# Row-by-row loading of the A operands for the first two products of the down projection

A Trainium2 kernel in raw Bass, reviewed for correctness before it was run.

## The reference

~~~python
import math
import jax, jax.numpy as jnp
from jax import lax
import numpy as np
D_MODEL = 1024
BATCH = 1
SEQ = 1024
DEPTH = 1
N_MEM = 256
HEAD_DIM = 64
N_DIL_HEADS = 8
N_FOX_HEADS = 8
DIL_WIDTH = N_DIL_HEADS * HEAD_DIM
FOX_WIDTH = N_FOX_HEADS * HEAD_DIM
MIX_WIDTH = DIL_WIDTH + FOX_WIDTH
IN_WIDTH = 3 * DIL_WIDTH + 3 * FOX_WIDTH + N_FOX_HEADS
DIL_CONFIGS = ((128, 1), (512, 4), (2048, 16))
BLOCK = 128
N_XATTN_HEADS = 4
XATTN_HEAD_DIM = D_MODEL // N_XATTN_HEADS
D_FF = 4 * D_MODEL
EPS = 1e-6
NEG = -1e30
kernel_name = "hybrid_dilated_fox_block"
def _rmsnorm(x, g):
    x32 = x.astype(jnp.float32)
    y = x32 * lax.rsqrt(jnp.mean(x32 * x32, axis=-1, keepdims=True) + EPS) * g.astype(jnp.float32)
    return y.astype(x.dtype)
def _alibi_slopes(n):
    return 2.0 ** (-(jnp.arange(1, n + 1, dtype=jnp.float32) * (8.0 / n)))
def _dilated_branch(q, k, v, slopes, window, dilation):
    B, S, H, Dh = q.shape
    span = dilation * BLOCK
    s_pad = -(-S // span) * span
    pad = ((0, 0), (0, s_pad - S), (0, 0), (0, 0))
    q, k, v = (jnp.pad(a, pad) for a in (q, k, v))
    L = s_pad // dilation
    nb = L // BLOCK
    def to_res(a):
        return a.reshape(B, L, dilation, H, Dh).transpose(0, 2, 1, 3, 4).reshape(B, dilation, nb, BLOCK, H, Dh)
    def with_prev(a):
        prev = jnp.pad(a, ((0, 0), (0, 0), (1, 0), (0, 0), (0, 0), (0, 0)))[:, :, :-1]
        return jnp.concatenate([prev, a], axis=3)
    qr = to_res(q)
    kb = with_prev(to_res(k))
    vb = with_prev(to_res(v))
    steps = window // dilation
    qi = jnp.arange(BLOCK)[:, None]
    kj = jnp.arange(2 * BLOCK)[None, :]
    delta = qi + BLOCK - kj
    blk = jnp.arange(nb)[:, None, None]
    valid = (delta >= 0) & (delta <= steps) & ((blk > 0) | (kj >= BLOCK))
    dist = (delta * dilation).astype(jnp.float32)
    bias = jnp.where(valid[:, None], -slopes[None, :, None, None] * dist[None, None], NEG)
    scale = 1.0 / math.sqrt(Dh)
    s = jnp.einsum('brnqhd,brnkhd->brnhqk', qr, kb).astype(jnp.float32) * scale + bias[None, None]
    lse = jax.nn.logsumexp(s, axis=-1)
    p = jnp.exp(s - lse[..., None])
    o = jnp.einsum('brnhqk,brnkhd->brnqhd', p, vb.astype(jnp.float32))
    o = o.reshape(B, dilation, L, H, Dh).transpose(0, 2, 1, 3, 4).reshape(B, s_pad, H, Dh)[:, :S]
    lse = lse.transpose(0, 1, 2, 4, 3).reshape(B, dilation, L, H).transpose(0, 2, 1, 3).reshape(B, s_pad, H)[:, :S]
    return o, lse
def _dilated_attention(q, k, v):
    slopes = _alibi_slopes(q.shape[2])
    outs, lses = [], []
    for window, dilation in DIL_CONFIGS:
        o, lse = _dilated_branch(q, k, v, slopes, window, dilation)
        outs.append(o)
        lses.append(lse)
    w = jax.nn.softmax(jnp.stack(lses, axis=0), axis=0)
    o = jnp.sum(w[..., None] * jnp.stack(outs, axis=0), axis=0)
    return o.astype(q.dtype)
def _forgetting_attention(q, k, v, log_f):
    B, S, H, Dh = q.shape
    nb = S // BLOCK
    c = jnp.cumsum(log_f, axis=1).transpose(0, 2, 1)
    qb = q.reshape(B, nb, BLOCK, H, Dh).transpose(1, 0, 2, 3, 4)
    cq = c.reshape(B, H, nb, BLOCK).transpose(2, 0, 1, 3)
    kpos = jnp.arange(S)
    scale = 1.0 / math.sqrt(Dh)
    def one_block(args):
        qblk, cblk, n = args
        s = jnp.einsum('bqhd,bkhd->bhqk', qblk, k).astype(jnp.float32) * scale
        s = s + (cblk[..., :, None] - c[:, :, None, :])
        qpos = n * BLOCK + jnp.arange(BLOCK)
        s = jnp.where((kpos[None, :] <= qpos[:, None])[None, None], s, NEG)
        p = jax.nn.softmax(s, axis=-1)
        return jnp.einsum('bhqk,bkhd->bqhd', p.astype(v.dtype), v)
    o = lax.map(one_block, (qb, cq, jnp.arange(nb)))
    return o.transpose(1, 0, 2, 3, 4).reshape(B, S, H, Dh)
def _hybrid_mixer(h, w_in, b_forget, w_out):
    B, S, _ = h.shape
    z = h @ w_in
    o0 = 3 * DIL_WIDTH
    o1 = o0 + 3 * FOX_WIDTH
    qa, ka, va = jnp.split(z[..., :o0], 3, axis=-1)
    qf, kf, vf = jnp.split(z[..., o0:o1], 3, axis=-1)
    gate = z[..., o1:]
    shp_a = (B, S, N_DIL_HEADS, HEAD_DIM)
    shp_f = (B, S, N_FOX_HEADS, HEAD_DIM)
    ya = _dilated_attention(qa.reshape(shp_a), ka.reshape(shp_a), va.reshape(shp_a))
    log_f = jax.nn.log_sigmoid(gate.astype(jnp.float32) + b_forget.astype(jnp.float32))
    yf = _forgetting_attention(qf.reshape(shp_f), kf.reshape(shp_f), vf.reshape(shp_f), log_f)
    y = jnp.concatenate([ya.reshape(B, S, DIL_WIDTH), yf.reshape(B, S, FOX_WIDTH).astype(ya.dtype)], axis=-1)
    return y @ w_out
def _cross_attention(h, m, w_xq, w_xk, w_xv, w_xo):
    B, S, _ = h.shape
    M = m.shape[1]
    q = (h @ w_xq).reshape(B, S, N_XATTN_HEADS, XATTN_HEAD_DIM)
    k = (m @ w_xk).reshape(B, M, N_XATTN_HEADS, XATTN_HEAD_DIM)
    v = (m @ w_xv).reshape(B, M, N_XATTN_HEADS, XATTN_HEAD_DIM)
    s = jnp.einsum('bqhd,bkhd->bhqk', q, k).astype(jnp.float32) / math.sqrt(XATTN_HEAD_DIM)
    p = jax.nn.softmax(s, axis=-1)
    o = jnp.einsum('bhqk,bkhd->bqhd', p.astype(v.dtype), v).reshape(B, S, N_XATTN_HEADS * XATTN_HEAD_DIM)
    return o @ w_xo
def _sq_relu_mlp(h, w_up, w_down):
    a = jax.nn.relu(h @ w_up)
    return (a * a) @ w_down
def setup_inputs(seed: int = 0) -> dict:
    key = jax.random.key(seed)
    ks = jax.random.split(key, 16)
    f32 = jnp.float32
    def w(k, shape):
        return jax.random.normal(k, shape, f32) * shape[0] ** -0.5
    def gain(k):
        return 1.0 + 0.05 * jax.random.normal(k, (D_MODEL,), f32)
    return {
        "x": jax.random.normal(ks[0], (BATCH, SEQ, D_MODEL), f32),
        "mem": jax.random.normal(ks[1], (BATCH, N_MEM, D_MODEL), f32),
        "g_mix": gain(ks[2]),
        "w_in": w(ks[3], (D_MODEL, IN_WIDTH)),
        "b_forget": 0.1 * jax.random.normal(ks[4], (N_FOX_HEADS,), f32),
        "w_out": w(ks[5], (MIX_WIDTH, D_MODEL)),
        "g_xattn": gain(ks[6]),
        "g_mem": gain(ks[7]),
        "w_xq": w(ks[8], (D_MODEL, N_XATTN_HEADS * XATTN_HEAD_DIM)),
        "w_xk": w(ks[9], (D_MODEL, N_XATTN_HEADS * XATTN_HEAD_DIM)),
        "w_xv": w(ks[10], (D_MODEL, N_XATTN_HEADS * XATTN_HEAD_DIM)),
        "w_xo": w(ks[11], (N_XATTN_HEADS * XATTN_HEAD_DIM, D_MODEL)),
        "g_mlp": gain(ks[12]),
        "w_up": w(ks[13], (D_MODEL, D_FF)),
        "w_down": w(ks[14], (D_FF, D_MODEL)),
        "g_final": gain(ks[15]),
    }
def reference(x, mem, g_mix, w_in, b_forget, w_out, g_xattn, g_mem, w_xq, w_xk, w_xv, w_xo,
              g_mlp, w_up, w_down, g_final):
    m = _rmsnorm(mem, g_mem)
    for _ in range(DEPTH):
        x = x + _hybrid_mixer(_rmsnorm(x, g_mix), w_in, b_forget, w_out)
        x = x + _cross_attention(_rmsnorm(x, g_xattn), m, w_xq, w_xk, w_xv, w_xo)
        x = x + _sq_relu_mlp(_rmsnorm(x, g_mlp), w_up, w_down)
    return _rmsnorm(x, g_final)
_drawn_inputs = setup_inputs
def setup_inputs(seed=0):
    import zlib
    import numpy as np
    out = dict(_drawn_inputs(seed))
    spreads = {}
    factors = {'b_forget': 2.707, 'g_xattn': 8.0, 'g_mem': 7.854, 'g_mlp': 6.335}
    for name, (base, spread) in spreads.items():
        noise = np.random.default_rng([zlib.crc32(name.encode()), seed]).standard_normal(out[name].shape)
        drawn = base * np.exp(spread * noise) if base else spread * noise
        out[name] = __import__('jax').numpy.asarray(drawn.astype(out[name].dtype))
    for name, factor in factors.items():
        out[name] = (out[name] * factor).astype(out[name].dtype)
    return out
~~~

## The kernel before

This version passed the check below.

Parts that the change does not touch are left out, as marked.

~~~python
import math
from contextlib import ExitStack
import numpy as np
import concourse.bass as bass
from concourse import mybir
P = 128
T = 1024
D = 1024
KT = D // P
TT = T // P
HALF = 512
N_MEM = 256
MT = N_MEM // P
HEAD = 64
PAIRS = 8
STEPS = 16
X_HEADS = 4
D_FF = 4096
GROUPS = D_FF // HALF
EPS = 1e-6
NEG = -1e30
DILATIONS = ((128, 1), (512, 4), (2048, 16))
GATE_COL = 6 * PAIRS // 2 * P
KB = 1024
V_, Q_, K_, GATE_ = range(4)
PAIR_TILES = ((V_, 0), (V_, 1), (Q_, 0), (K_, 0), (Q_, 1), (K_, 1))
FIRST_TILES = ((V_, 0), (Q_, 0), (K_, 0), (GATE_, 0), (GATE_, 1), (V_, 1), (Q_, 1), (K_, 1))
PRODUCTS = 3 * KT
KEY_BLOCKS = (1, 2, 3, 8, 1, 8, 2, 7, 4, 7, 3, 6, 4, 6, 5, 5)
LAST_BLOCKS = (1, 2, 1, 2, 3, 4, 3, 4, 6, 8, 7, 8, 7, 6, 5, 5)
S_BLOCKS = 11
FULL, SHORT, LAST_PAIR = range(3)
# ... lines 33 to 92 left out
X_HEAD = [("B", 3), ("W", 0), ("S", 0), ("W", 1), ("N", 0), ("S", 1), ("W", 2), ("N", 1), ("W", 3),
          ("T", 0), ("T", 1), ("S", 2)]
X_TAIL = [("N", 7), ("X", 5), ("T", 7), ("B", 4), ("B", 5), ("X", 6), ("B", 6), ("X", 7), ("B", 7),
# ... lines 96 to 102 left out
RAW_USED = [0, 0, 0, 0, 1, 0, 1, 0] + [m % 2 + (2 if m // 2 in (6, 8, 10, 12) else 0) for m in range(8, 72)]
Y_STEPS = (7, 8, 9, 10, 11, 12, 13, 14)
Y_PRODUCTS = 3 * (PAIRS - 1)
EARLY_PRODUCTS = 6
SHORT_PRODUCTS = 4 * PRODUCTS + 11
OWN_STEPS = 5
VT_STEPS = {FULL: (8, 10), SHORT: (10, 12), LAST_PAIR: ()}
def hybrid_layer(nc, x, mem, g_mix, w_in, b_forget, w_out, g_xattn, g_mem, w_xq, w_xk, w_xv, w_xo,
                 g_mlp, w_up, w_down, g_final, ident_c, masks_c, bias_c, out):
    f32, f32r = mybir.dt.float32, mybir.dt.float32r
    ALU, ACT, AX = mybir.AluOpType, mybir.ActivationFunctionType, mybir.AxisListType
# ... lines 114 to 120 left out
    op_rows = nc.dram_tensor("op_rows", (D_FF // 256, 7, 2, P, HALF), f32).ap()
    bias_rows = nc.dram_tensor("bias_rows", (2 * PAIRS, 8, T), f32).ap()
# ... lines 123 to 127 left out
    X = at("X", [P, TT, D], f32, 64)
# ... lines 129 to 152 left out
    V = [at(f"V{a}", [P, TT, P], f32, kb) for a, kb in enumerate((198, 118))]
    vT = at("vT", [P, T], f32, 114)
    S = at("S", [P, S_BLOCKS * P], f32, 202)
# ... lines 156 to 158 left out
    MASK_COL = D - 2 * P
# ... lines 160 to 187 left out
    a_lo = [at(f"a_lo{i}", [P, HALF], f32r, 160 + 4 * i) for i in range(7)]
    early, late = slice(0, HALF), slice(HALF, T)
    def quarter_at(name, dt, kb):
        return at(name, [P, 4, HALF], dt, kb)[:]
# ... lines 192 to 194 left out
    SB, shared = quarter_at("qSB", f32, 98), quarter_at("shared", f32, 194)
    opA = [(act_hi[:, 0:4, early], act_hi[:, 4:8, early]), (act_lo[:, 0:4, early], act_lo[:, 4:8, early]),
           (act_hi[:, 0:4, late], act_hi[:, 4:8, late])]
    opB = [(quarter_at(f"opB{i}_hi", f32r, kb), quarter_at(f"opB{i}_lo", f32r, kb + 8)) for i, kb in enumerate((134, 106))]
    f_hn = [at(f"f_hn{i}", [P, D], f32, 150 + 4 * i) for i in range(4)]
    f_gain = at("f_gain", [P, D], f32, 130)
    f_sq = at("f_sq", [P, D], f32, 166)
    with ExitStack() as ctx:
        def sem(name):
            return ctx.enter_context(nc.semaphore(name))
        psS = [ctx.enter_context(nc.psum_tensor(f"psS{i}", [P, 1024], f32)) for i in range(2)]
        psG = [ctx.enter_context(nc.psum_tensor(f"psG{i}", [P, HALF], f32)) for i in range(2)]
        psO = ctx.enter_context(nc.psum_tensor("psO", [P, 2, HALF], f32))
# ... lines 208 to 236 left out
        qk_hi = sem("qk_hi")
        raw_gate = sem("raw_gate")
        max_gate = sem("max_gate")
        max_done = sem("max_done")
        exp_done = sem("exp_done")
        inv_done = sem("inv_done")
        tr_done = sem("tr_done")
        pT_done = sem("pT_done")
        pv_done = sem("pv_done")
        o_out = sem("o_out")
        yt_done = sem("yt_done")
        y_hi = sem("y_hi")
        y_lo = sem("y_lo")
        n_sq = sem("n_sq")
        n_var = sem("n_var")
        n_std = sem("n_std")
        n_chain = sem("n_chain")
        n_hn = sem("n_hn")
        n_tr = sem("n_tr")
        n_hi = sem("n_hi")
        n_lo = sem("n_lo")
        sx_done = sem("sx_done")
        sx_max = sem("sx_max")
        sx_neg = sem("sx_neg")
        sx_exp = sem("sx_exp")
        sx_inv = sem("sx_inv")
        sx_norm = sem("sx_norm")
        sx_tr = sem("sx_tr")
        sx_hi = sem("sx_hi")
        sx_lo = sem("sx_lo")
        hi_out = sem("hi_out")
        up_out = sem("up_out")
        a_made = sem("a_made")
        a_hi_done = sem("a_hi_done")
        a_lo_done = sem("a_lo_done")
        op_stored = [sem(f"op_stored{i}") for i in range(7)]
        op_loaded = [sem(f"op_loaded{i}") for i in range(3)]
        quarter_loaded = {name: sem(f"{name}_loaded") for name in ("B11", "B12", "B21", "B22")}
        sums_made = sem("sums_made")
        op_hi = sem("op_hi")
        op_done = sem("op_done")
        part_done = sem("part_done")
        part_out = sem("part_out")
        shared_set = sem("shared_set")
        shared_made = sem("shared_made")
        out_stored = [sem(f"out_stored{i}") for i in range(4)]
        PRO_TILES = len(FIRST_TILES)
        B_TILES = PRO_TILES + 7 * len(PAIR_TILES)
        def S_of(kind, u):
            n = keys_of(kind)[u % STEPS]
            if kind == LAST_PAIR:
                return (S, S_odd)[u % 2][:, 0:n * P]
            first = 0 if u % 2 == 0 else S_BLOCKS - n
            return S[:, first * P:(first + n) * P]
        QK_COUNT = {j: n + 1 for n, j in enumerate(j for j, (chunk, _) in enumerate(PAIR_TILES) if chunk != V_)}
        LAST = len(PAIR_TILES) - 1
        SPLIT_AT = {FULL: {("T", 2): 1, ("PV", 6): 2, ("PV", 13): 3}, SHORT: {("T", 2): 1, ("PV", 9): 2}, LAST_PAIR: {}}
        B_BLOCKS = 3 * PAIRS
        def body_tile(p, j):
            return p * len(PAIR_TILES) + (PRO_TILES + j + 1)
        def pair_slot(par, chunk):
            return (3 * (1 - par) + chunk) % 2
        OUT_SLOTS = (3, 4, 5, 6, 0, 1, 2, 7)
        X_SLOTS = (3, 4)
        XO_SLOTS = (10, 11, 2, None, 6, 7, 8, 9)
        VW_SLOTS = (4, 10, 11, 2, 5, 6, 7, 8)
        MLP_SLOTS = (3, 4, 2, 1)
        LAST_COL = (PAIRS - 1) * P
        Y_PARTS = 2 * TT + 2
        OUT_STEPS = (1, 4, 7, 10)
        def raw_of(m):
            return RAW_USED[m], RAW_USED[:m + 1].count(RAW_USED[m])
        N_M, N_C, N_X, N_F = TT, TT + MT, 2 * TT + MT, 3 * TT + MT
        C_OUT, C_XK, C_XV, C_XQ, C_XO, C_MLP = 0, 8, 16, 24, 32, 40
        G_OUT = B_TILES
        G_XK = G_OUT + 2 * TT
        G_XV = G_XK + KT
        G_XQ = G_XV + KT
        G_VW = (G_XQ + 2 * KT, G_XQ + 3 * KT + TT)
        G_XO = (G_VW[0] + KT, G_VW[1] + KT)
        G_MLP = G_XO[1] + TT
        def wo_block(m):
            if XO_SLOTS[m] is None:
                return act_hi[:, 0:2, late], act_lo[:, 0:2, late]
            return rows(w_hi[XO_SLOTS[m]]), rows(w_lo[XO_SLOTS[m]])
        def rows(r):
            return r[:].rearrange("p (k n) -> p k n", n=HALF)
        def vw_bank(half, n):
            banks = (psO[:, 0, :], psO[:, 1, :], psG[0][:], psG[1][:])
            return banks[(n + 2 * half) % 4]
        def vw_tile(a, m, c):
            return a[VW_SLOTS[m]][:, c * HALF:(c + 1) * HALF]
        MADE = {"A11": 1, "A12": 2, "A21": 3, "S3": 4, "A22": 5, "S1": 6, "S2": 7, "S4": 8}
        OPS = ("A11", "A12", "S3", "A22", "S1", "S2", "S4")
        QUADS = D_FF // 256
        OWN_SLOTS = (MLP_SLOTS[0:2], MLP_SLOTS[2:4])
        def a_tile(name):
            return a_sq[("A11", "A12", "A21", "A22").index(name)] if name[0] == "A" else a_sum[int(name[1]) - 1]
        DOWN = (("A11", "B11", ((0, 0),)), ("A12", "B21", ((0, 0),)), ("S1", "T1", ((1, 1), (0, 1))), ("S2", "T2", ()),
                ("S4", "B22", ((0, 1),)), ("S3", "T3", ()), ("A22", "T4", ((1, 0),)))
        DOWN_GROUPS = D_FF // T
        N_PARTS = DOWN_GROUPS * len(DOWN)
        LAST_ORDER = (0, 3, 5, 2, 4, 1, 6)
        def part_kind(n):
            g, i = divmod(n, 7)
            return g, LAST_ORDER[i] if g == DOWN_GROUPS - 1 else i
        def sums_count(g, name):
            order = ("T1", "T2", "T3", "T4") if g == DOWN_GROUPS - 1 else ("T1", "T2", "T4", "T3")
            return 4 * g + order.index(name) + 1
        def b_source(g, name):
            late_sum = B11 if g == DOWN_GROUPS - 1 else SB
            return {"B11": B11, "B21": B21, "B22": B22, "T1": SB, "T2": late_sum, "T4": late_sum, "T3": B12}[name]
        def part_bank(n, s):
            low = (psS[0][:, 0:HALF], psS[0][:, HALF:T], psS[1][:, 0:HALF], psS[1][:, HALF:T])
            high = (psG[0][:], psG[1][:], psO[:, 0, :], psO[:, 1, :])
            return (low, high)[n % 2][s]
        def x_part(i, j, s):
            return X[:, 4 * i + s, j * HALF:(j + 1) * HALF]
        def y_part(e):
            if e < 2 * TT:
                t, part = divmod(e, 2)
                n = 4 - part
                return psG[part][:, 0:n * P].rearrange("p (k t) -> p k t", t=P), slice(4 * part, 4 * part + n), slice(t * P, (t + 1) * P)
            i = e - 2 * TT
            return psS[i][:, 0:HALF], PAIRS - 1, slice(i * HALF, (i + 1) * HALF)
        block = ctx.enter_context(nc.Block())
        def pair_cols(w, p, j):
            c = (p // 4) * 3 * HALF + {V_: 2, Q_: 0, K_: 1}[j] * HALF + (p % 4) * P
            return w[:, :, c:c + P]
        @block.sync
        def _(sp):
            def gain(i, dst, g):
                sp.dma_start(dst[:], g.rearrange("(a d) -> a d", a=1).to_broadcast([P, D])).then_inc(gain_loaded[i], 16)
            def raw_pair(p, j, col=None):
                src = w_in_k[:, :, bass.ds(col, P)] if col is not None else pair_cols(w_in_k, p, j)
                if not isinstance(p, int) or 3 * p + j:
                    sp.wait_ge(lo_done, p * 3 + j)
                    sp.sem_inc(raw_gate, 1)
                sp.dma_start(raw[0][:].rearrange("p (k n) -> p k n", n=P), src).then_inc(rawB, 16)
            def bias(heads, par):
                for h, head in enumerate(heads):
                    for side, dst in ((0, qb_), (1, klb)):
                        rows4 = bias_rows[bass.ds(head, 1), 4 * side:4 * side + 4, :].rearrange("o r n -> (o r) n")
# ... lines 380 to 409 left out
            for i in range(2):
                cols_i = slice(MASK_COL + i * P, MASK_COL + (i + 1) * P)
                sp.dma_start(X[:, :, cols_i], masks_c[3 * i].rearrange("p (b k) -> p b k", k=P)).then_inc(mask_loaded, 16)
            for j in range(2):
# ... lines 414 to 442 left out
                    before = max([n for n in range(m) if raw_of(n)[0] == raw_of(m)[0]], default=-1)
                    sp.wait_ge(lo_done, B_BLOCKS + before + 1)
                sp.dma_start(rows(raw[raw_of(m)[0]]), two_rows(w_out_k, m // 4, m % 4)).then_inc(rawC[raw_of(m)[0]], 16)
            for m in range(4):
                out_block(m)
            for t in range(TT):
                sp.wait_ge(yt_done, 2 * t + 2)
                sp.dma_start(X[:, t, 0:LAST_COL], x_t[t][:, 0:LAST_COL]).then_inc(x_loaded[t], 16)
            out_block(5)
            out_block(4)
            for i in range(2):
                sp.wait_ge(yt_done, 2 * TT + i + 1)
                for t in range(4 * i, 4 * i + 4):
                    sp.dma_start(X[:, t, LAST_COL:D], x_t[t][:, LAST_COL:D]).then_inc(x_rest[i], 16)
            gain(2, m_gain, g_mem)
            sp.dma_start(m_in[:], mem_t[0]).then_inc(m_loaded[0], 16)
            out_block(6)
            out_block(7)
            gain(1, c_gain, g_xattn)
            sp.wait_ge(n_hn, N_M + 1)
            sp.dma_start(m_in[:], mem_t[1]).then_inc(m_loaded[1], 16)
            for first, w in ((C_XK, w_xk_k), (C_XV, w_xv_k), (C_XQ, w_xq_k)):
                for n in range(KT):
                    x_block(first + n, w[:, :, n * P:(n + 1) * P])
            for m in range(8):
                raw_block(C_XO + m, m % 2, two_rows(w_xo_k, m // 4, m % 4), rows)
            sp.wait_ge(sx_tr, TT)
            gain(3, x_gain, g_mlp)
            with sp.Fori(0, DOWN_GROUPS) as g:
                for kk in range(4):
                    for i in range(2):
                        raw_block(g * 8 + (C_MLP + 2 * kk + i), i, w_up_k[:, :, bass.ds(g * T + (i * HALF + kk * P), P)], cols)
            def op_load(n):
                g, kind = part_kind(n)
                i = OPS.index(DOWN[kind][0])
                sp.wait_ge(op_stored[i], 32 * 4 * (g + 1))
                for part in range(2):
                    src = op_rows[4 * g:4 * g + 4, i, part, :, :].rearrange("k p n -> p k n")
                    sp.dma_start(opA[n % 3][part].bitcast(f32), src).then_inc(op_loaded[n % 3], 16)
            def w_quarter(name, dst, g, ff, half):
                rows = w_down[g * T + ff * HALF:g * T + (ff + 1) * HALF, half * HALF:(half + 1) * HALF]
                sp.dma_start(dst, rows.rearrange("(k p) n -> p k n", p=P)).then_inc(quarter_loaded[name], 16)
            sp.wait_ge(tile_done, G_MLP + 4)
            w_quarter("B11", B11, 0, 0, 0)
            gain(4, f_gain, g_final)
            sp.wait_ge(lo_done, B_BLOCKS + C_MLP + 2 * QUADS)
            w_quarter("B21", B21, 0, 1, 0)
            sp.wait_ge(tile_done, G_MLP + 4 * QUADS - 2)
            op_load(0)
            op_load(1)
            sp.wait_ge(tile_done, G_MLP + 4 * QUADS)
            w_quarter("B12", B12, 0, 0, 1)
            w_quarter("B22", B22, 0, 1, 1)
            op_load(2)
            for n in range(N_PARTS - 3):
                g, pos = divmod(n, 7)
                sp.wait_ge(part_done, 4 * (n + 1))
                op_load(n + 3)
                if g + 1 < DOWN_GROUPS:
                    if pos == 0:
                        sp.wait_ge(sums_made, sums_count(g, "T1"))
                        sp.wait_ge(op_done, 7 * g + 1)
                        w_quarter("B11", B11, g + 1, 0, 0)
                    elif pos == 3:
                        sp.wait_ge(sums_made, sums_count(g, "T3"))
                        sp.wait_ge(op_done, 7 * g + 5)
                        w_quarter("B21", B21, g + 1, 1, 0)
                        w_quarter("B22", B22, g + 1, 1, 1)
                    elif pos == 4:
                        sp.wait_ge(op_done, 7 * g + 6)
                        w_quarter("B12", B12, g + 1, 0, 1)
            for t in range(TT):
                sp.wait_ge(n_hn, N_F + t + 1)
# ... lines 516 to 519 left out
        def _(pool):
            with pool.Fori(0, QUADS) as q:
                for i in range(7):
                    pool.wait_ge(a_lo_done, q * 7 + (i + 1))
                    for part, src in enumerate((a_hi[i], a_lo[i])):
                        dst = op_rows[bass.ds(q, 1), i, part, :, :].rearrange("o p n -> (o p) n")
                        pool.dma_start(dst, src[:].bitcast(f32)).then_inc(op_stored[i], 16)
        @block.tensor
        def _(pe):
            def split_products(dst, parts, last_inc=None):
                n = len(parts)
                for k, (sh, sl, mh, ml) in enumerate(parts):
                    nc.tensor.matmul(dst, sh, mh, start=(k == 0), stop=False)
                    nc.tensor.matmul(dst, sh, ml, start=False, stop=False)
                    mm = nc.tensor.matmul(dst, sl, mh, start=False, stop=(k == n - 1))
                return mm
            def col_block(slot_hi, slot_lo, k):
                return slot_hi[:, k * P:(k + 1) * P], slot_lo[:, k * P:(k + 1) * P]
            def proj(j, chunk, half, r0, r1, slots):
                for r in range(r0, r1):
                    k, part = divmod(r, 3)
                    hi, lo = col_block(*slots[chunk], k)
                    mh = act_hi[:, k, half * HALF:(half + 1) * HALF]
                    ml = act_lo[:, k, half * HALF:(half + 1) * HALF]
                    a, b = ((hi, mh), (hi, ml), (lo, mh))[part]
                    mm = nc.tensor.matmul(psG[j % 2][:], a, b, start=(r == 0), stop=(r == 23))
                    if r == 23:
                        mm.then_inc(tile_done, 1)
            def scores(par, h, qb, u):
                n = (qb + 1) * P
                rows_q = slice(qb * P, (qb + 1) * P)
                for c in range(0, n, HALF):
                    dst = psS[u % 2][:, c:min(n, c + HALF)]
                    keys = slice(c, min(n, c + HALF))
                    nc.tensor.matmul(dst, qhl[par][h][:, rows_q], khh[par][h][:, keys], start=True, stop=False)
                    mm = nc.tensor.matmul(dst, qb_[par][h][:, rows_q], klb[par][h][:, keys], start=False, stop=True)
                mm.then_inc(qk_done, 1)
            def v_transposes(i, region):
                for b in range(4):
                    c = (4 * i + b) * P
                    mm = nc.tensor.transpose(psS[region][:, HALF + b * P:HALF + (b + 1) * P], vT[:, c:c + P], ident[:])
                mm.then_inc(vt_done, 1)
            def norm_tr(n, src):
                pe.wait_ge(n_hn, n + 1)
                if n >= 2:
                    pe.wait_ge(n_lo, n - 1)
                for k in range(KT):
                    mm = nc.tensor.transpose(psS[n % 2][:, k * P:(k + 1) * P], src[:, k * P:(k + 1) * P], ident[:])
                mm.then_inc(n_tr, 1)
            pe.wait_ge(consts_loaded, 16)
            for t in range(TT // 2 - 1):
                norm_tr(t, a_hn[t % 2])
            def first_tile(part):
                tok = slice(part * 256, (part + 1) * 256)
                mm = split_products(psG[0][:, tok], [(*col_block(w_hi[0], w_lo[0], k), act_hi[:, k, tok], act_lo[:, k, tok]) for k in range(KT)])
                if part:
                    mm.then_inc(tile_done, 1)
            pe.wait_ge(lo_done, 1)
            pe.wait_ge(n_lo, 2)
# ... lines 579 to 617 left out
            def pair_pe(p, par, which):
                has_next = which != LAST_PAIR
                for ev in pair_steps(which):
                    kind, u = ev[0], ev[1]
                    h, qb = step_of(which, u)
                    if kind == "T":
                        pe.wait_ge(exp_done, p * 16 + (u + 1))
                        for b in range(qb + 1):
                            mm = nc.tensor.transpose(psS[u % 2][:, b * P:(b + 1) * P], S_of(which, u)[:, b * P:(b + 1) * P], ident[:])
                        mm.then_inc(tr_done, 1)
                    elif kind == "QK":
                        if u >= 2:
# ... lines 630 to 642 left out
                    elif kind == "Y":
# ... lines 644 to 649 left out
                        for b in range(4 - part):
                            k = 4 * part + b
                            mm = nc.tensor.transpose(psG[part][:, b * P:(b + 1) * P], X[:, t, k * P:(k + 1) * P], ident[:])
                        mm.then_inc(yt_done, 1)
                    elif kind == "P":
                        early_products(*ev[1:])
# ... lines 656 to 670 left out
                    elif kind == "PV":
# ... lines 672 to 676 left out
                        for b in range(qb + 1):
                            mm = nc.tensor.matmul(psO[:, u % 2, 0:HEAD], pT[:, b * P:(b + 1) * P],
                                                  V[par][:, b, h * HEAD:(h + 1) * HEAD], start=(b == 0), stop=(b == qb))
                        mm.then_inc(pv_done, 1)
            def bias_count(p, par):
                if isinstance(p, int):
# ... lines 683 to 705 left out
            def last_y_transposes(i):
                pe.wait_ge(o_out, PAIRS * STEPS - (STEPS // 2, 0)[i])
                pe.wait_ge(pT_done, PAIRS * STEPS - 1 + i)
                for b in range(4):
                    mm = nc.tensor.transpose(psS[i][:, b * P:(b + 1) * P], X[:, 4 * i + b, LAST_COL:D], ident[:])
                mm.then_inc(yt_done, 1)
            last_y_transposes(0)
            early_products(0, EARLY_PRODUCTS, Y_PRODUCTS)
            early_products(1, 0, Y_PRODUCTS)
            last_y_transposes(1)
            for t in range(TT):
# ... lines 717 to 722 left out
                for r in range(Y_PRODUCTS if t < 2 else 0, PRODUCTS):
                    mm = out_product(t, r)
                mm.then_inc(tile_done, 1)
            def before_out(half, t):
                if t == 1:
# ... lines 728 to 759 left out
            def vw_products(m):
# ... lines 761 to 763 left out
                for c in range(MT):
                    n = MT * h + c
                    mem_c = slice(c * P, (c + 1) * P)
                    if half and n < 2:
                        pe.wait_ge(tile_out, G_VW[1] + n - 1)
# ... lines 769 to 772 left out
            def x_products(t, half):
                pe.wait_ge(tile_out, G_XO[half] + t - 1)
                if not half:
                    pe.wait_ge(sx_lo, t + 1)
                tok = slice(t * P, (t + 1) * P)
                for k in range(KT):
                    if t == 0:
                        pe.wait_ge(tile_out, G_VW[half] + k + 1)
                    m, c = 4 * half + k // 2, k % 2
                    dst = psG[t % 2][:]
                    nc.tensor.matmul(dst, act_hi[:, k, tok], vw_tile(w_hi, m, c), start=(k == 0), stop=False)
                    nc.tensor.matmul(dst, act_hi[:, k, tok], vw_tile(w_lo, m, c), start=False, stop=False)
                    mm = nc.tensor.matmul(dst, act_lo[:, k, tok], vw_tile(w_hi, m, c), start=False, stop=(k == KT - 1))
                mm.then_inc(tile_done, 1)
            def x_scores(t):
                if t == 0:
# ... lines 789 to 795 left out
                for h in range(X_HEADS):
                    for c in range(2):
                        mm = nc.tensor.matmul(psX[t % 3][:, h * N_MEM:(h + 1) * N_MEM], qx[:, 2 * h + c, t * P:(t + 1) * P],
                                              kx[:, 2 * h + c, :], start=(c == 0), stop=(c == 1))
                mm.then_inc(sx_done, 1)
            def x_transposes(t):
                pe.wait_ge(sx_norm, t + 1)
                for b in range(2 * X_HEADS):
                    h, c = divmod(b, 2)
                    mm = nc.tensor.transpose(psX[t % 3][:, b * P:(b + 1) * P], Sx[t % 3][:, h, c * P:(c + 1) * P], ident[:])
                mm.then_inc(sx_tr, 1)
            for kind, i in x_steps():
                if kind == "S":
                    x_scores(i)
                elif kind == "T":
                    x_transposes(i)
                elif kind == "W":
                    vw_products(i)
                elif kind == "X":
                    x_products(i, 0)
            for t in range(TT):
                x_products(t, 1)
                if t:
                    norm_tr(N_X + t - 1, x_hn[(N_X + t - 1) % 2])
            def up_quad(q, par, first=False):
                for j in range(4):
                    half, i = divmod(j, 2)
                    slot = OWN_SLOTS[par][i]
                    if half == 0:
                        pe.wait_ge(lo_done, q * 2 + (B_BLOCKS + C_MLP + i + 1))
                    if first and i == 0:
                        pe.wait_ge(n_lo, N_X + (half + 1) * TT // 2)
                    if first and j < 2:
                        pe.wait_ge(tile_out, G_MLP + j - 1)
                    else:
                        pe.wait_ge(up_out, q * 4 + (j - 1))
                    tok = slice(half * HALF, (half + 1) * HALF)
                    split_products(psG[j % 2][:], [(*col_block(w_hi[slot], w_lo[slot], k), act_hi[:, k, tok], act_lo[:, k, tok])
                                                   for k in range(KT)]).then_inc(tile_done, 1)
                    if first and j == 0:
                        norm_tr(N_X + TT - 1, x_hn[1])
            up_quad(0, 0, True)
            with pe.Fori(0, QUADS // 2 - 1) as it:
                up_quad(it * 2 + 1, 1)
                up_quad(it * 2 + 2, 0)
            up_quad(QUADS - 1, 1)
            def down_part(n):
                a_op, b_op = opA[n % 3], opB[n % 2]
                pe.wait_ge(op_loaded[n % 3], 32 * (n // 3 + 1))
                pe.wait_ge(op_done, n + 1)
                for s in range(4):
                    if n >= 2:
                        pe.wait_ge(part_out, 4 * (n - 2) + s + 1)
                    elif n == 1 and s < 2:
                        pe.wait_ge(up_out, 4 * QUADS)
                    tok = slice(s * P, (s + 1) * P)
                    for k in range(4):
                        for r, (a, b) in enumerate(((0, 0), (0, 1), (1, 0))):
                            mm = nc.tensor.matmul(part_bank(n, s), a_op[a][:, k, tok], b_op[b][:, k, :],
                                                  start=(k == 0 and r == 0), stop=(k == 3 and r == 2))
                    mm.then_inc(part_done, 1)
            for n in range(N_PARTS):
                down_part(n)
        @block.scalar
        def _(act):
            def split_hi(dst, src, sem_, *waits):
                for s_, v in waits:
                    act.wait_ge(s_, v)
                nc.scalar.activation(dst, src, ACT.Copy).then_inc(sem_, 1)
            def sq(n, src, *waits, squares=psO[:].rearrange("p a n -> p (a n)")):
                for s_, v in waits:
                    act.wait_ge(s_, v)
                if n:
                    act.wait_ge(n_sq, n)
                nc.scalar.activation(squares, src, ACT.Square, accum_out=sum_sq[:, n % 2:n % 2 + 1]).then_inc(n_sq, 1)
            def root(n):
                i = slice(n % 2, n % 2 + 1)
                act.wait_ge(n_var, n + 1)
                nc.scalar.activation(std[:, i], var[:, i], ACT.Sqrt).then_inc(n_std, 1)
            def norm_hi(n, dst):
                act.wait_ge(n_tr, n + 1)
                nc.scalar.activation(dst, psS[n % 2][:].rearrange("p (k t) -> p k t", t=P), ACT.Copy).then_inc(n_hi, 1)
            def act_tile(t):
                return act_hi[:, :, t * P:(t + 1) * P]
            act.wait_ge(ones_set, 1)
            nc.scalar.activation(newt[:, 1, :], newt[:, 0, :], ACT.Sqrt)
            for t in range(TT + 2):
                if t < TT:
                    sq(t, X[:, t, :], (x_loaded[t], 16))
                    root(t)
                if t >= 2:
# ... lines 887 to 893 left out
            def qk_hi_out(j, chunk, half, a):
                tok = slice(half * HALF, (half + 1) * HALF)
                for h in range(2):
                    src = psG[j % 2][h * HEAD:(h + 1) * HEAD, :]
                    places = (qhl[a][h][0:HEAD, tok], qb_[a][h][0:HEAD, tok]) if chunk == Q_ else \
                             (khh[a][h][0:HEAD, tok], khh[a][h][HEAD:P, tok])
                    for dst in places:
                        e = nc.scalar.activation(dst, src, ACT.Copy, scale=1.0 / math.sqrt(HEAD) if chunk == Q_ else 1.0)
                e.then_inc(qk_hi, 1)
            for j, (chunk, half) in enumerate(FIRST_TILES):
                if chunk in (Q_, K_) and j < PRO_TILES - 1:
                    act.wait_ge(tile_done, j + 1)
# ... lines 906 to 926 left out
            def y_hi_out(e):
                act.wait_ge(yt_done, e + 1)
                src, k, tok = y_part(e)
                nc.scalar.activation(act_hi[:, k, tok], src, ACT.Copy).then_inc(y_hi, 1)
            def pair_act(p, par, which):
                has_next = which != LAST_PAIR
# ... lines 933 to 1043 left out
            def op_hi_out(n):
                g, kind = part_kind(n)
                name = DOWN[kind][1]
                if n >= 2:
                    act.wait_ge(part_done, 4 * (n - 1))
                else:
                    act.wait_ge(tile_done, G_MLP + 4 * (QUADS - 1 + n))
                if name[0] == "T":
                    act.wait_ge(sums_made, sums_count(g, name))
# ... lines 1053 to 1061 left out
            def up_quad(q, par, first=False, last=False):
                for j in range(4):
                    act.wait_ge(tile_done, q * 4 + (G_MLP + j + 1))
                    if not first:
                        if j < 3:
                            act.wait_ge(a_made, q * 8 + (MADE[("S2", "S4", "S1")[j]] - 8))
                        else:
                            act.wait_ge(a_lo_done, q * 7 + (OPS.index("A22") + 1 - 7))
                    nc.scalar.activation(a_sq[j][:], psG[j % 2][:], ACT.Relu).then_inc(up_out, 1)
                    if first and j == 0:
                        norm_hi(N_X + TT - 1, act_tile(TT - 1))
# ... lines 1073 to 1087 left out
            for n in range(N_PARTS):
                if n + 1 < N_PARTS:
                    op_hi_out(n + 1)
                if n % 7 == 0:
                    g = n // 7
                    for s in range(4):
                        act.wait_ge(part_done, 4 * n + s + 1)
                        if g:
                            act.wait_ge(part_out, 4 * (n - 2) + s + 1)
                        nc.scalar.activation(shared[:, s, :], part_bank(n, s), ACT.Copy).then_inc(shared_set, 1)
            for t in range(TT):
                i, s = divmod(t, 4)
# ... lines 1100 to 1102 left out
        def _(dve):
# ... lines 1104 to 1134 left out
            def tile_rest(j, chunk, half, a, hi_count):
                tok = slice(half * HALF, (half + 1) * HALF)
                if chunk == V_:
                    nc.vector.tensor_copy(vT[:, tok], psG[j % 2][:]).then_inc(tile_out, 1)
                else:
                    dve.wait_ge(qk_hi, hi_count)
# ... lines 1141 to 1383 left out
            def op_lo_out(n):
                hi, lo = opB[n % 2]
                dve.wait_ge(op_hi, n + 1)
                g, kind = part_kind(n)
                nc.vector.tensor_tensor(lo, b_source(g, DOWN[kind][1]), hi.bitcast(f32), ALU.subtract).then_inc(op_done, 1)
            def sum_out(g, name):
                loaded = 16 * (g + 1)
# ... lines 1391 to 1393 left out
                if name == "T1":
                    dve.wait_ge(quarter_loaded["B11"], loaded)
                    dve.wait_ge(quarter_loaded["B12"], loaded)
                    if not g:
                        dve.wait_ge(a_lo_done, 7 * QUADS)
                elif name == "T2":
                    dve.wait_ge(quarter_loaded["B22"], loaded)
                    dve.wait_ge(sums_made, sums_count(g, "T1"))
                    dve.wait_ge(op_done, 7 * g + (1 if last else 3))
                elif name == "T4":
                    dve.wait_ge(op_done, 7 * g + (2 if last else 4))
                else:
                    dve.wait_ge(sums_made, sums_count(g, "T2" if last else "T4"))
                nc.vector.tensor_tensor(dst, a, b, ALU.subtract).then_inc(sums_made, 1)
            def part_add(n, s):
                g, pos = part_kind(n)
                last = g == DOWN_GROUPS - 1
                shares = {3: ((0, 1),), 5: ((1, 0), (1, 1))} if last else {4: ((0, 1),), 5: ((1, 0), (1, 1))}
                dve.wait_ge(part_done, 4 * n + s + 1)
                if pos == 0:
                    dve.wait_ge(shared_set, 4 * g + s + 1)
                    nc.vector.tensor_tensor(x_part(0, 0, s), x_part(0, 0, s), shared[:, s, :], ALU.add).then_inc(part_out, 1)
                if pos in (3, 5):
                    e = nc.vector.tensor_tensor(shared[:, s, :], shared[:, s, :], part_bank(n, s), ALU.add)
                    e.then_inc(shared_made if pos in shares else part_out, 1)
                added = DOWN[pos][2] if pos else ()
                for i, j in added:
                    dve.wait_ge(part_out, 4 * n + s)
                    e = nc.vector.tensor_tensor(x_part(i, j, s), x_part(i, j, s), part_bank(n, s),
                                                ALU.subtract if pos == 6 else ALU.add)
# ... lines 1424 to 1429 left out
                if pos != 0 and (pos != 3 or last):
                    e.then_inc(part_out, 1)
            def up_lo(q, name):
                i = OPS.index(name)
# ... lines 1434 to 1438 left out
            def up_quad(q, par, first=False, last=False):
                for j in range(4):
                    dve.wait_ge(up_out, q * 4 + (j + 1))
                    nc.vector.tensor_tensor(a_sq[j][:], a_sq[j][:], a_sq[j][:], ALU.mult).then_inc(a_made, 1)
                    if first and j == 0:
# ... lines 1444 to 1496 left out
_INS = ["x", "mem", "g_mix", "w_in", "b_forget", "w_out", "g_xattn", "g_mem", "w_xq", "w_xk", "w_xv", "w_xo",
# ... lines 1498 to 1510 left out
def kernel(**inputs):
# ... lines 1512 to 1515 left out
    for name in _INS:
        a = np.ascontiguousarray(inputs[name])
        arrays[f"in_{name}_dram"] = a
        args.append(nc.dram_tensor(f"in_{name}_dram", a.shape, mybir.dt.from_np(a.dtype), kind="ExternalInput").ap())
    for name, a in _shape_constants().items():
        arrays[f"const_{name}_dram"] = a
        args.append(nc.dram_tensor(f"const_{name}_dram", a.shape, mybir.dt.from_np(a.dtype), kind="ExternalInput").ap())
    args.append(nc.dram_tensor("out_0_dram", (1, T, D), mybir.dt.float32, kind="ExternalOutput").ap())
# ... lines 1524 to 1527 left out
~~~

## The change

The MLP down projection begins by waiting for whole A operands to come back from the `op_rows` scratch tensor. For parts 0 and 1 the load is cut into four row blocks, each with its hi and lo halves, signalled on `row_loaded[k]`. The tensor engine walks k outermost over four PSUM banks, so it can start as soon as the first row block has arrived. Later parts keep the whole-operand load, with the `op_loaded` counts adjusted for the two parts that no longer use it.

~~~diff
--- before.py
+++ after.py
@@ -269,8 +269,9 @@
         a_made = sem("a_made")
         a_hi_done = sem("a_hi_done")
         a_lo_done = sem("a_lo_done")
         op_stored = [sem(f"op_stored{i}") for i in range(7)]
+        row_loaded = [sem(f"row_loaded{k}") for k in range(4)]
         op_loaded = [sem(f"op_loaded{i}") for i in range(3)]
         quarter_loaded = {name: sem(f"{name}_loaded") for name in ("B11", "B12", "B21", "B22")}
         sums_made = sem("sums_made")
         op_hi = sem("op_hi")
@@ -333,8 +334,9 @@
         def a_tile(name):
             return a_sq[("A11", "A12", "A21", "A22").index(name)] if name[0] == "A" else a_sum[int(name[1]) - 1]
         DOWN = (("A11", "B11", ((0, 0),)), ("A12", "B21", ((0, 0),)), ("S1", "T1", ((1, 1), (0, 1))), ("S2", "T2", ()),
                 ("S4", "B22", ((0, 1),)), ("S3", "T3", ()), ("A22", "T4", ((1, 0),)))
+        BY_ROW = 2
         DOWN_GROUPS = D_FF // T
         N_PARTS = DOWN_GROUPS * len(DOWN)
         LAST_ORDER = (0, 3, 5, 2, 4, 1, 6)
         def part_kind(n):
@@ -475,8 +477,13 @@
             def op_load(n):
                 g, kind = part_kind(n)
                 i = OPS.index(DOWN[kind][0])
                 sp.wait_ge(op_stored[i], 32 * 4 * (g + 1))
+                if n < BY_ROW:
+                    for k in range(4):
+                        for part in range(2):
+                            sp.dma_start(opA[n][part][:, k, :].bitcast(f32), op_rows[4 * g + k, i, part, :, :]).then_inc(row_loaded[k], 16)
+                    return
                 for part in range(2):
                     src = op_rows[4 * g:4 * g + 4, i, part, :, :].rearrange("k p n -> p k n")
                     sp.dma_start(opA[n % 3][part].bitcast(f32), src).then_inc(op_loaded[n % 3], 16)
             def w_quarter(name, dst, g, ff, half):
@@ -840,15 +847,26 @@
                 up_quad(it * 2 + 2, 0)
             up_quad(QUADS - 1, 1)
             def down_part(n):
                 a_op, b_op = opA[n % 3], opB[n % 2]
-                pe.wait_ge(op_loaded[n % 3], 32 * (n // 3 + 1))
+                if n < BY_ROW:
+                    pe.wait_ge(op_done, n + 1)
+                    if n == 1:
+                        pe.wait_ge(up_out, 4 * QUADS)
+                    for k in range(4):
+                        pe.wait_ge(row_loaded[k], 32 * (n + 1))
+                        for s in range(4):
+                            tok = slice(s * P, (s + 1) * P)
+                            for r, (a, b) in enumerate(((0, 0), (0, 1), (1, 0))):
+                                mm = nc.tensor.matmul(part_bank(n, s), a_op[a][:, k, tok], b_op[b][:, k, :],
+                                                      start=(k == 0 and r == 0), stop=(k == 3 and r == 2))
+                            if k == 3:
+                                mm.then_inc(part_done, 1)
+                    return
+                pe.wait_ge(op_loaded[n % 3], 32 * (n // 3 + (1 if n % 3 >= BY_ROW else 0)))
                 pe.wait_ge(op_done, n + 1)
                 for s in range(4):
-                    if n >= 2:
-                        pe.wait_ge(part_out, 4 * (n - 2) + s + 1)
-                    elif n == 1 and s < 2:
-                        pe.wait_ge(up_out, 4 * QUADS)
+                    pe.wait_ge(part_out, 4 * (n - 2) + s + 1)
                     tok = slice(s * P, (s + 1) * P)
                     for k in range(4):
                         for r, (a, b) in enumerate(((0, 0), (0, 1), (1, 0))):
                             mm = nc.tensor.matmul(part_bank(n, s), a_op[a][:, k, tok], b_op[b][:, k, :],
~~~

## The check

The check is the build for the chip, then a run in the instruction-level simulator with its race detector on. The run must end, and the outputs must be finite and agree with the reference within bounds. The ways it can end:

A. it passes
B. a data race: two accesses to the same memory (SBUF, PSUM or DRAM) that nothing orders, a PSUM bank conflict among them
C. a semaphore race: a wait that different increments can meet, or an increment or clear that is not ordered with a wait and can change what the wait sees
D. deadlock or hang: instructions wait on each other for ever, whether the build finds the cycle, the simulator stops, or the run times out
E. NaN or inf turns up in an output or on the way
F. wrong values: finite, but they differ from the reference by more than the check allows
G. a read of memory that was never written or still holds another tile's data, or an access out of bounds
H. the build refuses the kernel: no space, an operand or instruction that the hardware rules do not allow, or a check of the builder such as low-precision accumulation
I. the chip stops the program with an error

## The review, before the run

**Row semaphores (least trusted).** `op_load(0)` and `op_load(1)` run back to back on SP. Between them stands only `sp.wait_ge(op_stored[i], 32 * 4 * (g + 1))`. For part 1 that is the store of A12 in quads 0–3, finished long before `tile_done` reaches `G_MLP + 4 * QUADS - 2`. Nothing makes the second load wait for part 0's data or for the PE's wait on it.

Each `row_loaded[k]` therefore receives four increments of 16 from DMAs that can all be in flight: part 0 hi, part 0 lo, part 1 hi, part 1 lo. The PE waits `pe.wait_ge(row_loaded[k], 32 * (n + 1))`, which is 32 for part 0. Any two of the four transfers reach 32, and so do partial engine increments from all four.

For example, part 0 hi (16) plus part 1 hi (16) make 32, and partial increments from all four could release the PE while `opA[0][1][:, k, :]` is still being written. The wait for 64 at n = 1 is sound, since 64 is the total.

Issue order on one queue does not close this. The Trainium skill's DMA page says completion is not FIFO per issuing engine, and that two in-flight DMAs sharing a semaphore can satisfy a wait before the earlier one has landed; it prescribes one semaphore per in-flight slot.

The old code kept that rule. Parts 0, 1 and 2 had `op_loaded[0..2]`, and part n+3 reused a semaphore only after `sp.wait_ge(part_done, 4 * (n + 1))`. The new array is indexed by k alone, so the two parts share it. A detector that asks whether different increments can meet a wait should report this. It passes only if same-queue DMAs are modelled as completing in order.

**`op_loaded` counts: safe.** Slots 0 and 1 are first incremented by parts 3 and 4, and `32 * (n // 3 + 0)` gives 32 for both. Slot 2 starts at part 2 with 32, then 64 at part 5.

**Reuse of `opA`: safe.** Parts 0 and 1 overwrite the early halves of `act_hi` and `act_lo`. The last quad has finished its two early tiles at `4 * QUADS - 2`, and its last two tiles read the late halves. Part 3 overwrites `opA[0]` only after `part_done` reaches 4, which follows every matmul of part 0.

**PSUM accumulation: safe.** Putting k outermost leaves four groups open, but `part_bank(n, s)` gives each s its own 2 KiB bank: halves of `psS` for n = 0, `psG` and `psO` for n = 1. `start` fires once per bank at k = 0, r = 0, and `stop` at k = 3, r = 2.

**PSUM readers: safe.** `part_done` is incremented four times in s order at k = 3, so `4 * n + s + 1` still means bank s is complete. The readers of bank s touch a different bank from the ones still being written.

**Bank reuse at n = 1: safe.** `pe.wait_ge(up_out, 4 * QUADS)` now precedes all of part 1, so ScalarE has read the last `psG` tiles. For n ≥ 2 the wait on `part_out` is the old one with the dead branches removed.

**Deadlock: none found.** `op_done` for parts 0 and 1 depends on up-projection tiles and the B operands, not on any down part. SP posts all sixteen row loads without waiting for any down part.

**Shapes and dtypes: safe.** `opA[n][part][:, k, :]` is [128, 512], bitcast to f32. `op_rows[4 * g + k, i, part, :, :]` is [128, 512] f32 with 2 KiB runs, and g is 0 for both parts. All eight row slices per part are written, so no read is uninitialised.

**Numerics.** Each bank sums the same twelve products in the same k, r order.

Chances: A 0.22, B 0.06, C 0.66, D 0.01, E 0.01, F 0.01, G 0.01, H 0.01, I 0.01.

Forecast: C.

## The result

The version failed with a semaphore race.

~~~text
SemaphoreRace: PE (I-6459) waits for semaphore $188 row_loaded0 >= 32, which can be met by SP (I-584) (incremented it to 16), SP (I-585) (incremented it to 32) and also by SP (I-593) (incremented it to 48), SP (I-594) (incremented it to 64): on hardware the wait may pass after either.
~~~

## The repair

A later version passed the same check. Against the failing version:

~~~diff
--- before.py
+++ after.py
@@ -11,18 +11,19 @@
 HALF = 512
 N_MEM = 256
 MT = N_MEM // P
 HEAD = 64
 PAIRS = 8
 STEPS = 16
 X_HEADS = 4
 D_FF = 4096
 GROUPS = D_FF // HALF
+BY_ROW = 2
 EPS = 1e-6
 NEG = -1e30
 DILATIONS = ((128, 1), (512, 4), (2048, 16))
 GATE_COL = 6 * PAIRS // 2 * P
 KB = 1024
 V_, Q_, K_, GATE_ = range(4)
 PAIR_TILES = ((V_, 0), (V_, 1), (Q_, 0), (K_, 0), (Q_, 1), (K_, 1))
 FIRST_TILES = ((V_, 0), (Q_, 0), (K_, 0), (GATE_, 0), (GATE_, 1), (V_, 1), (Q_, 1), (K_, 1))
 PRODUCTS = 3 * KT
@@ -264,19 +265,19 @@
         sx_tr = sem("sx_tr")
         sx_hi = sem("sx_hi")
         sx_lo = sem("sx_lo")
         hi_out = sem("hi_out")
         up_out = sem("up_out")
         a_made = sem("a_made")
         a_hi_done = sem("a_hi_done")
         a_lo_done = sem("a_lo_done")
         op_stored = [sem(f"op_stored{i}") for i in range(7)]
-        row_loaded = [sem(f"row_loaded{k}") for k in range(4)]
+        row_loaded = [[sem(f"row_loaded{n}{k}") for k in range(4)] for n in range(BY_ROW)]
         op_loaded = [sem(f"op_loaded{i}") for i in range(3)]
         quarter_loaded = {name: sem(f"{name}_loaded") for name in ("B11", "B12", "B21", "B22")}
         sums_made = sem("sums_made")
         op_hi = sem("op_hi")
         op_done = sem("op_done")
         part_done = sem("part_done")
         part_out = sem("part_out")
         shared_set = sem("shared_set")
         shared_made = sem("shared_made")
@@ -329,19 +330,18 @@
             return a[VW_SLOTS[m]][:, c * HALF:(c + 1) * HALF]
         MADE = {"A11": 1, "A12": 2, "A21": 3, "S3": 4, "A22": 5, "S1": 6, "S2": 7, "S4": 8}
         OPS = ("A11", "A12", "S3", "A22", "S1", "S2", "S4")
         QUADS = D_FF // 256
         OWN_SLOTS = (MLP_SLOTS[0:2], MLP_SLOTS[2:4])
         def a_tile(name):
             return a_sq[("A11", "A12", "A21", "A22").index(name)] if name[0] == "A" else a_sum[int(name[1]) - 1]
         DOWN = (("A11", "B11", ((0, 0),)), ("A12", "B21", ((0, 0),)), ("S1", "T1", ((1, 1), (0, 1))), ("S2", "T2", ()),
                 ("S4", "B22", ((0, 1),)), ("S3", "T3", ()), ("A22", "T4", ((1, 0),)))
-        BY_ROW = 2
         DOWN_GROUPS = D_FF // T
         N_PARTS = DOWN_GROUPS * len(DOWN)
         LAST_ORDER = (0, 3, 5, 2, 4, 1, 6)
         def part_kind(n):
             g, i = divmod(n, 7)
             return g, LAST_ORDER[i] if g == DOWN_GROUPS - 1 else i
         def sums_count(g, name):
             order = ("T1", "T2", "T3", "T4") if g == DOWN_GROUPS - 1 else ("T1", "T2", "T4", "T3")
             return 4 * g + order.index(name) + 1
@@ -475,19 +475,19 @@
                     for i in range(2):
                         raw_block(g * 8 + (C_MLP + 2 * kk + i), i, w_up_k[:, :, bass.ds(g * T + (i * HALF + kk * P), P)], cols)
             def op_load(n):
                 g, kind = part_kind(n)
                 i = OPS.index(DOWN[kind][0])
                 sp.wait_ge(op_stored[i], 32 * 4 * (g + 1))
                 if n < BY_ROW:
                     for k in range(4):
                         for part in range(2):
-                            sp.dma_start(opA[n][part][:, k, :].bitcast(f32), op_rows[4 * g + k, i, part, :, :]).then_inc(row_loaded[k], 16)
+                            sp.dma_start(opA[n][part][:, k, :].bitcast(f32), op_rows[4 * g + k, i, part, :, :]).then_inc(row_loaded[n][k], 16)
                     return
                 for part in range(2):
                     src = op_rows[4 * g:4 * g + 4, i, part, :, :].rearrange("k p n -> p k n")
                     sp.dma_start(opA[n % 3][part].bitcast(f32), src).then_inc(op_loaded[n % 3], 16)
             def w_quarter(name, dst, g, ff, half):
                 rows = w_down[g * T + ff * HALF:g * T + (ff + 1) * HALF, half * HALF:(half + 1) * HALF]
                 sp.dma_start(dst, rows.rearrange("(k p) n -> p k n", p=P)).then_inc(quarter_loaded[name], 16)
             sp.wait_ge(tile_done, G_MLP + 4)
             w_quarter("B11", B11, 0, 0, 0)
@@ -847,19 +847,19 @@
                 up_quad(it * 2 + 2, 0)
             up_quad(QUADS - 1, 1)
             def down_part(n):
                 a_op, b_op = opA[n % 3], opB[n % 2]
                 if n < BY_ROW:
                     pe.wait_ge(op_done, n + 1)
                     if n == 1:
                         pe.wait_ge(up_out, 4 * QUADS)
                     for k in range(4):
-                        pe.wait_ge(row_loaded[k], 32 * (n + 1))
+                        pe.wait_ge(row_loaded[n][k], 32)
                         for s in range(4):
                             tok = slice(s * P, (s + 1) * P)
                             for r, (a, b) in enumerate(((0, 0), (0, 1), (1, 0))):
                                 mm = nc.tensor.matmul(part_bank(n, s), a_op[a][:, k, tok], b_op[b][:, k, :],
                                                       start=(k == 0 and r == 0), stop=(k == 3 and r == 2))
                             if k == 3:
                                 mm.then_inc(part_done, 1)
                     return
                 pe.wait_ge(op_loaded[n % 3], 32 * (n // 3 + (1 if n % 3 >= BY_ROW else 0)))
~~~

## Which parts matter

Each of these was run through the same check:

- only the part of the repair at lines 20 to 20 (from `EPS = 1e-6`) of the failing version: failed with a semaphore race, as before

## Why

**The shared counter.** The change creates four semaphores, indexed by row block only: `row_loaded = [sem(f"row_loaded{k}") for k in range(4)]`. Both early parts increment them, through `.then_inc(row_loaded[k], 16)` inside `if n < BY_ROW:`. The tensor engine tells the parts apart by value alone: `pe.wait_ge(row_loaded[k], 32 * (n + 1))`, which is 32 for part 0 and 64 for part 1.

**No order between the parts.** SP calls `op_load(0)` and `op_load(1)` one after the other. The only wait between their transfers is `sp.wait_ge(op_stored[i], 32 * 4 * (g + 1))`. That wait concerns the stores of A12 to `op_rows`. It says nothing about whether part 0's loads have landed or whether PE has passed its wait.

**The message, counted out.** Part 0 issues eight transfers, two for each of four rows. Taking SP numbers as consecutive, I-584 to I-591 are those eight, with I-584 and I-585 for row 0. I-592 is then the `op_stored` wait of part 1, and I-593 and I-594 are part 1's row 0. This fits the four numbers in the message.

In issue order the increments bring `row_loaded0` to 16, 32, 48 and 64. The wait for 32 is meant for I-584 and I-585. All four transfers can be in flight together, and any two full increments make 32. The value 32 therefore does not prove that both halves of part 0's row 0 have arrived.

The wait for 64 in part 1 is not ambiguous, because 64 is the sum of all increments. Rows 1 to 3 have the same structure as row 0. The message names only row 0.

**Why the old form was accepted.** Parts 0, 1 and 2 used three different `op_loaded` semaphores. A semaphore came back into use only in `op_load(n + 3)`, after `sp.wait_ge(part_done, 4 * (n + 1))`. That wait follows all matmuls of part n, and so follows PE's wait on that semaphore.

**What the repair does.** Three lines work together:
- the declaration becomes a 2 by 4 array;
- the increment goes to `row_loaded[n][k]`;
- the wait becomes `pe.wait_ge(row_loaded[n][k], 32)`.

Each semaphore now receives exactly two increments of 16 in the whole kernel, and the wait asks for their full sum. No other transfer can stand in for a missing one. This cures the fault rather than silencing the check: part 0's matmuls on a row now wait for both halves of that row. The sixteen loads may still all be in flight.

**What has nothing to do with the race.** Moving `BY_ROW = 2` to module level is support only. The new declaration uses `range(BY_ROW)` above the place where the local assignment stood, so the name must exist earlier. The run with only the added module constant failed with a semaphore race as before.

The changed `op_loaded` count, the loop with k outermost and the simplified `part_out` wait all stayed in the version that passed.

**Not settled.** The three semaphore lines were not run apart from the `BY_ROW` move. No run shows PE actually reading an incomplete row, or wrong values in an output. Making SP wait for part 0's rows before it issues part 1 might also restore the order. That is not run, and it would give up overlap.

## On a chip

Yes, it could do harm: the Trainium skill's page "DMA: Bandwidth & Descriptors" says DMAs need not complete in issue order and that two in flight on one semaphore can fill a wait early, with stale reads seen on trn2 in one test program. Here PE could multiply old bytes of `act_hi` as part 0's A operand and give wrong sums without an error. How often that would happen in this kernel is not shown, since nothing was run on a chip.

## The review in hindsight

The review was right, and it put the fault first as its least trusted place. The deciding step was to list every increment of one `row_loaded[k]` and then ask what stands between the two loads: "Nothing makes the second load wait for part 0's data or for the PE's wait on it." It then worked out that part 0 hi plus part 1 hi already make 32, and that the wait for 64 is sound.

It also compared the new indexing with the old `op_loaded` scheme, where reuse follows `part_done`. That showed which ordering the change had dropped. Its condition for passing, that same-queue DMAs be modelled as completing in order, is settled by the message: the checker does not count issue order on SP as completion order.

Its remark that the A12 stores were "finished long before" `tile_done` reaches its count was not proved from a line. The fault does not depend on it, because that wait does not order part 0's loads in either case.

## What to carry to other kernels

For each DMA semaphore, list all increments that may be outstanding at a wait. Check that the wait needs the full sum of the increments it is meant for, and that any further increment of the same semaphore is issued only once these are known to have landed or the waiter has passed. Issue order on one queue does not separate two transfers that share a counter.
